# A change to a kernel

A Trainium2 kernel in Tile. Each change is traced through the code before it is run; then its result is given, and at the end why.

## The reference

~~~python
import jax, jax.numpy as jnp
from jax import lax
import numpy as np
D_MODEL = 1024
BATCH = 1
SEQ = 512
DEPTH = 2
CHUNK = 64
N_MIXERS = 2
N_A_LAYERS = (DEPTH + 1) // 2
N_B_LAYERS = DEPTH // 2
SGU_CHUNK = 2 * CHUNK
SGU_HALF = D_MODEL
SGU_GROUPS = 16
SGU_GROUP_DIM = SGU_HALF // SGU_GROUPS
RWKV_HEAD_DIM = 64
RWKV_HEADS = D_MODEL // RWKV_HEAD_DIM
DECAY_LORA = 64
AAA_LORA = 64
GATE_LORA = 160
GN_EPS = 64e-5
N_SHIFT_MIX = 6
FFN_DIM = 2816
CONV_WIDTH = 3
RMS_EPS = 1e-6
kernel_name = "hybrid_sgu_rwkv7_convffn_trunk"
def rms_norm(x, g):
    xf = x.astype(jnp.float32)
    y = xf * lax.rsqrt(jnp.mean(xf * xf, axis=-1, keepdims=True) + RMS_EPS)
    return (y * g.astype(jnp.float32)).astype(x.dtype)
def sgu_mixer(h, w_in, b_in, g_v, w_s, b_s, w_out):
    B, S, _ = h.shape
    z = jax.nn.gelu(h @ w_in + b_in, approximate=False)
    u, v = jnp.split(z, 2, axis=-1)
    v = rms_norm(v, g_v)
    n_blk = S // SGU_CHUNK
    v = v.reshape(B, n_blk, SGU_CHUNK, SGU_GROUPS, SGU_GROUP_DIM)
    causal = jnp.tril(jnp.ones((SGU_CHUNK, SGU_CHUNK), dtype=bool))
    w_causal = jnp.where(causal[None], w_s, 0)
    v = jnp.einsum('gts,bnsgc->bntgc', w_causal, v) + b_s.T[None, None, :, :, None]
    y = u * v.reshape(B, S, SGU_HALF)
    return y @ w_out
def token_shift(x):
    return jnp.pad(x, ((0, 0), (1, 0), (0, 0)))[:, :-1]
def wkv7_scan(r, w, k, v, a, b):
    B, S, H, N = r.shape
    def step(state, inp):
        r_t, w_t, k_t, v_t, a_t, b_t = inp
        sa = jnp.einsum('bhvk,bhk->bhv', state, a_t)
        state = (state * w_t[:, :, None, :]
                 + sa[..., None] * b_t[:, :, None, :]
                 + v_t[..., None] * k_t[:, :, None, :])
        y_t = jnp.einsum('bhvk,bhk->bhv', state, r_t)
        return state, y_t
    xs = tuple(jnp.swapaxes(t, 0, 1) for t in (r, w, k, v, a, b))
    s0 = jnp.zeros((B, H, N, N), jnp.float32)
    _, ys = lax.scan(step, s0, xs)
    return jnp.swapaxes(ys, 0, 1)
def rwkv7_mixer(h, mu, w_r, w_k, w_v, w_o, w0, w1, w2, a0, a1, a2,
                g1, g2, k_k, k_a, r_k, ln_w, ln_b):
    B, S, D = h.shape
    H, N = RWKV_HEADS, RWKV_HEAD_DIM
    f32 = jnp.float32
    xx = token_shift(h) - h
    xr = h + xx * mu[0]
    xw = h + xx * mu[1]
    xk = h + xx * mu[2]
    xv = h + xx * mu[3]
    xa = h + xx * mu[4]
    xg = h + xx * mu[5]
    r = xr @ w_r
    k = xk @ w_k
    v = xv @ w_v
    w = -jax.nn.softplus(-(w0 + jnp.tanh(xw @ w1) @ w2)) - 0.5
    a = jax.nn.sigmoid(a0 + (xa @ a1) @ a2)
    g = jax.nn.sigmoid(xg @ g1) @ g2
    def heads(t):
        return t.reshape(B, S, H, N).astype(f32)
    kk = heads(k * k_k)
    kk = kk * lax.rsqrt(jnp.maximum(jnp.sum(kk * kk, -1, keepdims=True), 1e-24))
    k = k * (1 + (a - 1) * k_a)
    r_h, k_h, v_h, a_h = heads(r), heads(k), heads(v), heads(a)
    decay = jnp.exp(-jnp.exp(heads(w)))
    y = wkv7_scan(r_h, decay, k_h, v_h, -kk, kk * a_h)
    mean = jnp.mean(y, -1, keepdims=True)
    var = jnp.mean(jnp.square(y - mean), -1, keepdims=True)
    y = ((y - mean) * lax.rsqrt(var + GN_EPS)).reshape(B, S, D)
    y = y * ln_w.astype(f32) + ln_b.astype(f32)
    bonus = jnp.sum(r_h * k_h * r_k.astype(f32), -1, keepdims=True) * v_h
    y = (y + bonus.reshape(B, S, D)).astype(h.dtype)
    return (y * g) @ w_o
def conv_ffn(h, w_up, conv_w, conv_b, w_down):
    S = h.shape[1]
    z = h @ w_up
    zp = jnp.pad(z, ((0, 0), (CONV_WIDTH - 1, 0), (0, 0)))
    z = sum(zp[:, j:j + S] * conv_w[j] for j in range(CONV_WIDTH)) + conv_b
    gate, val = jnp.split(z, 2, axis=-1)
    return (jax.nn.silu(gate) * val) @ w_down
def setup_inputs(seed: int = 0) -> dict:
    key = jax.random.key(seed)
    ks = iter(jax.random.split(key, 40))
    f32 = jnp.float32
    def nrm(shape, scale):
        return jax.random.normal(next(ks), shape, f32) * scale
    def gain(shape):
        return 1.0 + 0.05 * jax.random.normal(next(ks), shape, f32)
    D, NA, NB = D_MODEL, N_A_LAYERS, N_B_LAYERS
    H2, F2 = 2 * SGU_HALF, 2 * FFN_DIM
    return {
        "x": nrm((BATCH, SEQ, D), 1.0),
        "norm_mix_g": gain((DEPTH, D)),
        "norm_ffn_g": gain((DEPTH, D)),
        "norm_final_g": gain((D,)),
        "sgu_w_in": nrm((NA, D, H2), D ** -0.5),
        "sgu_b_in": nrm((NA, H2), 0.02),
        "sgu_g_v": gain((NA, SGU_HALF)),
        "sgu_w_s": nrm((NA, SGU_GROUPS, SGU_CHUNK, SGU_CHUNK), 0.5 * SGU_CHUNK ** -0.5),
        "sgu_b_s": gain((NA, SGU_GROUPS, SGU_CHUNK)),
        "sgu_w_out": nrm((NA, SGU_HALF, D), SGU_HALF ** -0.5),
        "rwkv_mu": jax.random.uniform(next(ks), (NB, N_SHIFT_MIX, D), f32),
        "rwkv_w_r": nrm((NB, D, D), D ** -0.5),
        "rwkv_w_k": nrm((NB, D, D), D ** -0.5),
        "rwkv_w_v": nrm((NB, D, D), D ** -0.5),
        "rwkv_w_o": nrm((NB, D, D), D ** -0.5),
        "rwkv_w0": jax.random.uniform(next(ks), (NB, D), f32, minval=-6.0, maxval=-1.0),
        "rwkv_w1": nrm((NB, D, DECAY_LORA), 0.1 * D ** -0.5),
        "rwkv_w2": nrm((NB, DECAY_LORA, D), 0.1 * DECAY_LORA ** -0.5),
        "rwkv_a0": nrm((NB, D), 0.1),
        "rwkv_a1": nrm((NB, D, AAA_LORA), 0.1 * D ** -0.5),
        "rwkv_a2": nrm((NB, AAA_LORA, D), 0.1 * AAA_LORA ** -0.5),
        "rwkv_g1": nrm((NB, D, GATE_LORA), D ** -0.5),
        "rwkv_g2": nrm((NB, GATE_LORA, D), GATE_LORA ** -0.5),
        "rwkv_k_k": 0.85 + 0.05 * jax.random.normal(next(ks), (NB, D), f32),
        "rwkv_k_a": gain((NB, D)),
        "rwkv_r_k": nrm((NB, RWKV_HEADS, RWKV_HEAD_DIM), 0.1),
        "rwkv_ln_w": gain((NB, D)),
        "rwkv_ln_b": nrm((NB, D), 0.02),
        "ffn_w_up": nrm((DEPTH, D, F2), D ** -0.5),
        "ffn_conv_w": nrm((DEPTH, CONV_WIDTH, F2), CONV_WIDTH ** -0.5),
        "ffn_conv_b": nrm((DEPTH, F2), 0.02),
        "ffn_w_down": nrm((DEPTH, FFN_DIM, D), FFN_DIM ** -0.5),
    }
def reference(x, norm_mix_g, norm_ffn_g, norm_final_g,
              sgu_w_in, sgu_b_in, sgu_g_v, sgu_w_s, sgu_b_s, sgu_w_out,
              rwkv_mu, rwkv_w_r, rwkv_w_k, rwkv_w_v, rwkv_w_o,
              rwkv_w0, rwkv_w1, rwkv_w2, rwkv_a0, rwkv_a1, rwkv_a2,
              rwkv_g1, rwkv_g2, rwkv_k_k, rwkv_k_a, rwkv_r_k, rwkv_ln_w, rwkv_ln_b,
              ffn_w_up, ffn_conv_w, ffn_conv_b, ffn_w_down):
    h = x
    for i in range(DEPTH):
        hn = rms_norm(h, norm_mix_g[i])
        j = i // N_MIXERS
        if i % N_MIXERS == 0:
            h = h + sgu_mixer(hn, sgu_w_in[j], sgu_b_in[j], sgu_g_v[j],
                              sgu_w_s[j], sgu_b_s[j], sgu_w_out[j])
        else:
            h = h + rwkv7_mixer(hn, rwkv_mu[j], rwkv_w_r[j], rwkv_w_k[j], rwkv_w_v[j], rwkv_w_o[j],
                                rwkv_w0[j], rwkv_w1[j], rwkv_w2[j],
                                rwkv_a0[j], rwkv_a1[j], rwkv_a2[j],
                                rwkv_g1[j], rwkv_g2[j], rwkv_k_k[j], rwkv_k_a[j], rwkv_r_k[j],
                                rwkv_ln_w[j], rwkv_ln_b[j])
        h = h + conv_ffn(rms_norm(h, norm_ffn_g[i]), ffn_w_up[i], ffn_conv_w[i],
                         ffn_conv_b[i], ffn_w_down[i])
    return rms_norm(h, norm_final_g)
_drawn_inputs = setup_inputs
def setup_inputs(seed=0):
    import zlib
    import numpy as np
    out = dict(_drawn_inputs(seed))
    spreads = {}
    factors = {'sgu_b_in': 3.023,
     'sgu_g_v': 4.26,
     'rwkv_w1': 8.0,
     'rwkv_w2': 8.0,
     'rwkv_a0': 3.486,
     'rwkv_a1': 8.0,
     'rwkv_a2': 8.0,
     'rwkv_ln_w': 2.834,
     'rwkv_ln_b': 8.0,
     'ffn_conv_b': 2.958}
    for name, (base, spread) in spreads.items():
        noise = np.random.default_rng([zlib.crc32(name.encode()), seed]).standard_normal(out[name].shape)
        drawn = base * np.exp(spread * noise) if base else spread * noise
        out[name] = __import__('jax').numpy.asarray(drawn.astype(out[name].dtype))
    for name, factor in factors.items():
        out[name] = (out[name] * factor).astype(out[name].dtype)
    return out
~~~

## The kernel

This version passes the check below. Parts that the changes do not touch are left out, as marked.

~~~python
import math
from contextlib import ExitStack
import numpy as np
import concourse.bacc as bacc
import concourse.bass as bass
import concourse.tile as tile
from concourse import mybir
from concourse.bass_utils import run_bass_kernel_spmd
F32 = mybir.dt.float32
F32R = mybir.dt.float32r
AF = mybir.ActivationFunctionType
ALU = mybir.AluOpType
AX = mybir.AxisListType
PSUM = bass.MemoryType.PSUM
DRAM = bass.MemoryType.DRAM
P = 128
D = 1024
KT = 8
T = 512
NF = 22
C = 64
NCH = T // C
RMS_EPS = 1e-6
GN_EPS = 64e-5
C1 = -0.5 * math.exp(-0.5)
RATES = ((1.0, 6), (1.2, 6, 0.5), (1, 1, 0.8))
BANKS = dict(mm=3, aux=3, e=1, us=1)
PARAMS = [
    ("norm_mix_g", 16), ("norm_ffn_g", 16), ("norm_final_g", 8), ("b_u", 8), ("mu", 48),
    ("w0", 8), ("a0", 8), ("k_k", 8), ("k_a", 8), ("r_k", 8), ("ln_w", 8), ("ln_b", 8),
    ("conv_w", 264), ("conv_b", 88),
]
POFF, _o = {}, 0
for _n, _c in PARAMS:
    POFF[_n] = _o
    _o += _c
NPAR = _o
COFF = dict(ident=0, bones=128, center=256, masks=384, smask=512, causal=768, blk2=896, one=898)
NCST = 899
def constants():
    c = np.zeros((P, NCST), np.float32)
    i = np.arange(P)
    same = (i[:, None] // C) == (i[None, :] // C)
    c[:, 0:128] = np.eye(P)
    c[:, 128:256] = same
    c[:, 256:384] = np.eye(P) - same / C
    s, t = (i % C)[:, None], np.arange(C)[None, :]
    c[:, 384:448] = s < t
    c[:, 448:512] = s <= t
    c[:, 512:768] = (np.arange(256) % C != 0)[None, :]
    c[:, 768:896] = i[:, None] <= i[None, :]
    c[:, 896:898] = (i[:, None] // C) == np.arange(2)[None, :]
    c[:, 898] = 1.0
    return c
def layout(inp):
    f = {k: np.asarray(v) for k, v in inp.items()}
    def cols(a):
        return a.reshape(-1, P).T
    def tile_m(w):
        k, m = w.shape
        return w.reshape(k // P, P, m // P, P).transpose(2, 1, 0, 3).reshape(m // P, P, (k // P) * P)
    def tile_k(w):
        n = w.shape[1] // 512
        return w.reshape(4, 2, P, n, 512).transpose(3, 0, 2, 1, 4).reshape(n, 4, P, 1024)
    a = {}
    a["xT"] = f["x"][0].T.reshape(KT, P, T)
# ... lines 67 to 79 left out
    a["wk"] = tile_m(f["rwkv_w_k"][0])
    a["wo"] = tile_m(f["rwkv_w_o"][0])
    l1 = [f[n][0].reshape(KT, P, 64).transpose(1, 0, 2) for n in ("rwkv_w1", "rwkv_a1")]
    g1 = f["rwkv_g1"][0].reshape(KT, P, 160).transpose(1, 0, 2)
# ... lines 84 to 95 left out
    a["cst"] = constants()
    return {k: np.ascontiguousarray(v) for k, v in a.items()}
class Emit:
    def __init__(self, ctx, tc, A, out):
        self.tc, self.nc, self.A, self.out = tc, tc.nc, A, out
        nc = tc.nc
        self.gp = gp = ctx.enter_context(tc.tile_pool(name="gp", bufs=1))
        self.wp = ctx.enter_context(tc.tile_pool(name="wp", bufs=2))
        self.xr = ctx.enter_context(tc.tile_pool(name="xring", bufs=1))
        self.cst = gp.tile([P, NCST], F32, name="cst")
        self.par = gp.tile([P, NPAR], F32, name="par")
        self.hz = [gp.tile([P, T + 1], F32, name=f"h{k}") for k in range(KT)]
# ... lines 108 to 114 left out
        self.ps = ctx.enter_context(tc.tile_pool(name="ps", bufs=1, space=PSUM))
        self.n = self.turn = 0
        self.x = []
    def c(self, name, w, rows=slice(0, P)):
        return self.cst[rows, COFF[name]:COFF[name] + w]
    def p(self, name, j):
        o = POFF[name] + j
        return self.par[:, o:o + 1]
    def uid(self, s):
        self.n += 1
        return f"{s}_{self.n}"
    def acc(self, tag=None):
        if tag is None:
            self.turn = 1 - self.turn
            tag = ("mm", "aux")[self.turn]
        return self.ps.tile([P, T], F32, tag=tag, bufs=BANKS[tag], name=self.uid(tag))
    def dense_steps(self, acc, w, xs, c0=0, step=2):
        for k in range(0, len(xs), step):
            self.dense(acc, w, xs[k:k + step], first=k == 0, last=k + step >= len(xs), c0=c0 + k * P)
            yield
    def split(self, pool, src, shape, tag, bufs=None, scale=None, rows=None, lo_eng=None):
        nc = self.nc
        hi = pool.tile(shape, F32R, tag=tag + "h", bufs=bufs, name=self.uid(tag + "h"))
        lo = pool.tile(shape, F32R, tag=tag + "l", bufs=bufs, name=self.uid(tag + "l"))
        r = slice(0, P) if rows is None else slice(0, rows)
        n = src.shape[-1]
        if scale is None:
            nc.scalar.copy(hi[r, :n], src)
            (lo_eng or nc.vector).tensor_tensor(lo[r, :n], src, hi[r, :n].bitcast(F32), ALU.subtract)
        else:
            nc.scalar.activation(hi[r, :n], src, AF.Copy, scale=scale)
            nc.vector.scalar_tensor_tensor(lo[r, :n], src, scale, hi[r, :n].bitcast(F32), ALU.mult, ALU.subtract)
        return hi, lo
    def weights(self, src, n=1024, rows=P, part=512):
        w = self.wp.tile([P, 1024], F32, tag="w32", bufs=2, name=self.uid("w32"))
        self.nc.sync.dma_start(w[:rows, :n], src)
        return part, [self.split(self.wp, w[:rows, c:min(c + part, n)], [P, 512], "w", bufs=3, rows=rows)
                      for c in range(0, n, part)]
    @staticmethod
    def wcols(w, c, n, rows=slice(None)):
        part, t = w
        i, o = divmod(c, part)
        return t[i][0][rows, o:o + n], t[i][1][rows, o:o + n]
    def mm3(self, acc, w, x, first, last):
        mm = self.nc.tensor.matmul
        (wh, wl), (xh, xl) = w, x
        mm(acc, wh, xh, start=first, stop=False)
        mm(acc, wh, xl, start=False, stop=False)
        mm(acc, wl, xh, start=False, stop=last)
    def dense(self, acc, w, xs, ncol=P, first=True, last=True, c0=0):
        for k, x in enumerate(xs):
            self.mm3(acc, self.wcols(w, c0 + k * ncol, ncol), x, first and k == 0, last and k == len(xs) - 1)
    def operand(self, src, scale=None, lo_eng=None):
        return self.split(self.xr, src, [P, T], "mx", bufs=10, scale=scale, lo_eng=lo_eng)
    def absorb(self, k, gain):
        nc = self.nc
        if k == 0:
            self.x = []
        if gain is not None:
            self.x.append(self.operand(self.h[k], scale=self.p(*gain[:1], gain[1] + k)))
        if k == 0:
            self.ss = self.gp.tile([P, T], F32, tag="ss", bufs=1, name=self.uid("ss"))
            nc.scalar.activation(self.ss, self.h[k], AF.Square)
        else:
            sq = self.gp.tile([P, T], F32, tag="sq", bufs=2, name=self.uid("sq"))
            nc.scalar.activation(sq, self.h[k], AF.Square)
            (nc.vector if k == KT - 1 else nc.gpsimd).tensor_tensor(self.ss, self.ss, sq, ALU.add)
    def rstd(self):
# ... lines 183 to 186 left out
        r = self.gp.tile([P, 4], F32, tag="rt", bufs=1, name=self.uid("rt"))
# ... lines 188 to 192 left out
        rb = self.gp.tile([P, T], F32, tag="rb", bufs=1, name=self.uid("rb"))
        nc.scalar.copy(rb, z)
        return r, rb
    def rsqrt(self, pool, out, src, scale, eps):
        nc = self.nc
        n = src.shape[-1]
        m = pool.tile([P, n], F32, tag=f"rs{n}", bufs=2, name=self.uid("rs"))
        nc.vector.tensor_scalar(m, src, scale, eps, ALU.mult, ALU.add)
        nc.gpsimd.tensor_tensor(out, m, self.mhalf.to_broadcast([P, n]), ALU.pow)
    def sgu(self, gain):
        nc, tc, A = self.nc, self.tc, self.A
        with ExitStack() as ctx:
            sp = ctx.enter_context(tc.tile_pool(name="sgu", bufs=1))
            x = self.x
            r, rb = self.rstd()
            bvg = sp.tile([P, 2, D], F32, name="bvg")
            nc.sync.dma_start(bvg, A["bvg"].unsqueeze(0).to_broadcast([P, 2, D]))
            bs = sp.tile([P, KT, P], F32, name="bs")
# ... lines 211 to 213 left out
            ws = sp.tile([P, 16, P], F32, name="ws")
# ... lines 215 to 218 left out
            vt = [sp.tile([P, D], F32, name=f"vt{b}") for b in range(4)]
            ssv = sp.tile([P, 2, 4], F32, name="ssv")
            junk = sp.tile([P, 512], F32, name="junk")
# ... lines 222 to 236 left out
            sv = sp.tile([P, 4], F32, name="sv")
            rv = sp.tile([P, 4], F32, name="rv")
# ... lines 239 to 243 left out
            for m in range(KT):
# ... lines 245 to 247 left out
                u = sp.tile([P, T], F32, tag="u", bufs=3, name=self.uid("u"))
# ... lines 249 to 256 left out
                t = sp.tile([P, T], F32, tag="sg", bufs=2, name=self.uid("sg"))
# ... lines 258 to 267 left out
    def ffn(self, l, gain):
        nc, tc, A = self.nc, self.tc, self.A
        with ExitStack() as ctx:
            fp = ctx.enter_context(tc.tile_pool(name=f"ffn{l}", bufs=1))
            x = self.x
            _, rb = self.rstd()
            zs = [fp.tile([P, T + 2], F32, name=f"z{i}") for i in range(4)]
# ... lines 275 to 278 left out
            def cw(j, i):
                return self.p("conv_w", (l * 3 + j) * 44 + i)
            for j in range(NF):
                cv = []
                for i in (j, NF + j):
# ... lines 284 to 289 left out
                    c = fp.tile([P, T], F32, tag="cv", bufs=4, name=self.uid("cv"))
# ... lines 291 to 304 left out
    def final(self, gain):
        nc, tc = self.nc, self.tc
        with ExitStack() as ctx:
            fp = ctx.enter_context(tc.tile_pool(name="fin", bufs=1))
            _, rb = self.rstd()
            for k in range(KT):
                o = fp.tile([P, T], F32, tag="o", bufs=3, name=self.uid("o"))
                nc.vector.scalar_tensor_tensor(o, self.h[k], self.p("norm_final_g", k), rb, ALU.mult, ALU.mult)
                nc.sync.dma_start(self.out[k], o)
    def dump(self, gain):
        for k in range(KT):
            self.nc.sync.dma_start(self.out[k], self.h[k])
    def rwkv(self, gain):
        nc, tc, A = self.nc, self.tc, self.A
        V, S, G = nc.vector, nc.scalar, nc.gpsimd
        with ExitStack() as ctx:
            r = self.r = type("Rwkv", (), {})()
            dp = r.dp = ctx.enter_context(tc.tile_pool(name="rdram", bufs=1, space=DRAM))
            r.hd = [dp.tile([P, T], F32, name=f"hd{p}") for p in range(KT)]
            r.gd = [dp.tile([4, P, T], F32, name=f"gd{g}") for g in range(2)]
            r.std = dp.tile([NCH, P, KT, 2, P], F32, name="std")
            r.lpd = dp.tile([NCH, 2, KT, C, P], F32, name="lpd")
            r.btd = dp.tile([NCH, P, KT, 2, C], F32, name="btd")
            r.vtd = dp.tile([NCH, P, KT, C], F32, name="vtd")
            rp = ctx.enter_context(tc.tile_pool(name="rw", bufs=1))
            dpar = rp.tile([P, 6, KT], F32, name="dpar")
            omu = rp.tile([P, 48], F32, name="omu")
            r.gc = rp.tile([P, KT, NCH], F32, name="gc")
            r.rt = [rp.tile([P, 4, T], F32, name=f"rt{g}") for g in range(2)]
            def pr(name):
                return self.par[:, POFF[name]:POFF[name] + KT]
# ... lines 336 to 343 left out
            xp = ctx.enter_context(tc.tile_pool(name="mix", bufs=1))
            r.lr = [xp.tile([P, T], F32R, name="lrh"), xp.tile([P, T], F32R, name="lrl")]
            def mix(i, k):
                j = i * KT + k
                t = xp.tile([P, T], F32, tag="mt", bufs=2, name=self.uid("mt"))
                S.activation(t, self.hz[k][:, 0:T], AF.Copy, scale=self.p("mu", j))
                V.scalar_tensor_tensor(t, self.h[k], omu[:, j:j + 1], t, ALU.mult, ALU.add)
                return self.operand(t, lo_eng=G)
            r.mix = mix
            with ExitStack() as actx:
                self.rwkv_first(r, omu, actx.enter_context(tc.tile_pool(name="first", bufs=1)))
            self.rwkv_main(r, ctx, gain)
    def rwkv_first(self, r, omu, ep):
        nc, A = self.nc, self.A
        V, S, G = nc.vector, nc.scalar, nc.gpsimd
# ... lines 359 to 361 left out
        def tmp(tag, bufs, w=T):
            return ep.tile([P, w], F32, tag=tag, bufs=bufs, name=self.uid(tag))
        def lowrank(src, n, scales, rows=P):
            w32 = self.wp.tile([P, 1024], F32, tag="w32", bufs=2, name=self.uid("w32"))
            nc.sync.dma_start(w32[:, 0:KT * n], src)
            wk = w32[:, 0:KT * n].rearrange("p (k j c) -> p k j c", k=KT, j=len(scales))
            for j, sc in enumerate(scales):
                V.tensor_tensor(wk[:, :, j], wk[:, :, j], sc.unsqueeze(2).to_broadcast([P, KT, n // len(scales)]), ALU.mult)
            w = 512, [self.split(self.wp, w32[:, c:c + 512], [P, 512], "w", bufs=3) for c in range(0, KT * n, 512)]
            a = self.acc()
            self.dense(a[0:n], w, hx, ncol=n)
            return a[0:n]
        lw = [lowrank(A["l1"], P, [f[:, :, 1], f[:, :, 4]]) for f in (om, mu)]
        _, rb = self.rstd()
        def shifted(now, before, n):
            t, u = tmp("lt", 2), tmp("lu", 2, T + 1)
            G.memset(u[:, 0:1], 0.0)
            V.tensor_tensor(t[0:n], now, rb[0:n], ALU.mult)
            V.tensor_tensor(u[0:n, 1:], before, rb[0:n], ALU.mult)
            G.tensor_tensor(t[0:n], t[0:n], u[0:n, 0:T], ALU.add)
            return t
# ... lines 383 to 422 left out
    def rwkv_main(self, r, ctx, gain):
        nc, tc, A = self.nc, self.tc, self.A
        V, S, G = nc.vector, nc.scalar, nc.gpsimd
        h0, h1 = slice(0, 64), slice(64, 128)
        H = (h0, h1)
        std, lpd, btd, vtd, rt, gc, dq = r.std, r.lpd, r.btd, r.vtd, r.rt, r.gc, r.dq
        U = 4
        W2 = U * C
        ip = ctx.enter_context(tc.tile_pool(name="invert", bufs=1))
        ctx = ctx.enter_context(ExitStack())
        ep = ctx.enter_context(tc.tile_pool(name="pairs", bufs=1))
        def tile_(shape, tag, bufs):
            return ep.tile(shape, F32, tag=tag, bufs=bufs, name=self.uid(tag))
        def tmp(tag, bufs, w=W2):
            return tile_([P, w], tag, bufs)
        def c3(t):
            return t.rearrange("p (c t) -> p c t", t=C)
        def bc(t, n):
            return t.unsqueeze(2).to_broadcast([t.shape[0], t.shape[1], n])
        ks, xk, xv, done, vdone = {}, [], [], set(), set()
        l2 = [ep.tile([P, D], F32R, name=f"l2{t}") for t in "hl"]
        w32 = self.wp.tile([P, 1024], F32, tag="w32", bufs=2, name=self.uid("w32"))
# ... lines 445 to 449 left out
        def keys():
            xk.extend(r.mix(2, k) for k in range(KT))
            for m in range(KT):
                w = self.weights(A["wk"][m])
                a = self.acc("mm")
                yield from self.dense_steps(a, w, xk)
                ks[m] = tmp("key", KT, T)
                S.copy(ks[m], a)
                yield
        def values():
            for j in range(2):
                xv.extend(r.mix(3, k) for k in range(4 * j, 4 * j + 4))
                yield
            for m in range(KT):
                g, i = divmod(m, 4)
                w = self.weights(A["wv"][m])
                a = self.acc("mm")
                yield from self.dense_steps(a, w, xv)
                v = tmp("v", 2, T)
                S.copy(v, a)
                vt = tile_([P, NCH, C], "vt", 2)
                q = self.acc("mm")
                for b in range(4):
                    nc.tensor.matmul(q[:, b * P:(b + 1) * P], v[:, b * P:(b + 1) * P], self.c("center", P),
                                     start=True, stop=True)
                q4 = q.rearrange("p (b h f) -> p b h f", b=4, h=2)
                for hd in range(2):
                    for par in range(2):
                        S.copy(vt[H[1 - hd], par::2, :], q4[H[par], :, hd, :])
                nc.sync.dma_start(vtd[:, :, m].rearrange("c p f -> p c f"), vt)
                while m not in done:
                    yield
                q = self.acc("mm")
                nc.tensor.matmul(q, self.c("bones", P), rt[g][:, i, :], start=True, stop=True)
                b = rt[g][:, i, :]
                V.tensor_tensor(b, q, v, ALU.mult)
                S.activation(b, b, AF.Identity, bias=self.p("ln_b", m))
                vdone.add(m)
                yield
        def decay(p, hf, u):
            cols, ch = slice(hf * W2, (hf + 1) * W2), slice(hf * U, (hf + 1) * U)
            k = ks[p][:, cols]
            th, u.ta = tmp("t1", 3), tmp("t1", 3)
            for j, x in enumerate((th, u.ta)):
                a = self.acc(("e", "us")[j])
                self.mm3(a[:, 0:W2], [t[H[j], p * P:(p + 1) * P] for t in l2], [t[H[j], cols] for t in r.lr], True, True)
                S.activation(x, a[:, 0:W2], AF.Tanh, scale=0.5, bias=dq(j, p))
            u.kn = tmp("t4", 4)
            S.activation(u.kn, k, AF.Copy, scale=dq(2, p))
            V.tensor_scalar(th, th, 1.0, None, ALU.add)
            yield
            cum = tmp("t2", 2)
            V.tensor_tensor_scan(cum, self.c("smask", W2), th, 0.0, ALU.mult, ALU.add)
            u.gt = tile_([P, U, C + 1], "gt", 2)
            G.memset(u.gt[:, :, 0:1], 1.0)
            S.activation(u.gt[:, :, 1:], c3(cum), AF.Exp, scale=C1)
            u.ei = tmp("t3", 2)
            S.activation(u.ei, cum, AF.Exp, scale=-C1)
            V.tensor_copy(gc[:, p, ch], u.gt[:, :, C])
            yield
            sq = tmp("t2", 2)
            S.activation(sq, u.kn, AF.Square)
            q = self.acc("aux")
            for b in range(U // 2):
                nc.tensor.matmul(q[:, 2 * b:2 * b + 2], sq[:, b * P:(b + 1) * P], self.c("blk2", 2),
                                 start=True, stop=True)
            u.n2 = tile_([P, 2, U], "n2", 2)
            G.memset(u.n2, 1.0)
            for hd in range(2):
                for par in range(2):
                    V.tensor_scalar(u.n2[H[hd], hd, par::2], q[H[par], hd:U:2], 1e-24, None, ALU.max)
            V.reciprocal(u.n2, u.n2)
            yield
        def pair(p, hf, u):
            g, i = divmod(p, 4)
            cols, ch = slice(hf * W2, (hf + 1) * W2), slice(hf * U, (hf + 1) * U)
            k, rr = ks[p][:, cols], rt[g][:, i, cols]
            gt, ei, kn, n2 = u.gt, u.ei, u.kn, u.n2
            ar = tile_([P, U, 2, C], "ar", 2)
            G.tensor_tensor(ar[:, :, 0, :], c3(kn), gt[:, :, 0:C], ALU.mult)
            G.tensor_tensor(ar[:, :, 1, :], c3(rr), gt[:, :, 1:], ALU.mult)
            for hd in range(2):
                nc.sync.dma_start(std[ch, H[hd], p, hd, :].rearrange("c p t -> p c t"),
                                  ar[H[hd]].rearrange("p c a t -> p c (a t)"))
            kp = tmp("t4", 4)
            V.tensor_scalar(kp, u.ta, dq(4, p), dq(5, p), ALU.mult, ALU.add)
            G.tensor_tensor(kp, kp, k, ALU.mult)
            bk = tile_([P, U, 3, C], "bk", 2)
            V.scalar_tensor_tensor(u.ta, u.ta, 1.0, ei, ALU.add, ALU.mult)
            V.scalar_tensor_tensor(bk[:, :, 0, :], c3(kn), -0.5, c3(u.ta), ALU.mult, ALU.mult)
            S.copy(bk[:, :, 2, :], bk[:, :, 0, :])
            G.tensor_tensor(bk[:, :, 1, :], c3(kp), c3(ei), ALU.mult)
            V.scalar_tensor_tensor(rr, rr, self.p("r_k", p), kp, ALU.mult, ALU.mult)
            yield
            masks = self.c("masks", P)
            for hd in range(2):
                def bkc(c):
                    return bk[H[hd], c, hd:hd + 2, :].rearrange("p a t -> p (a t)")
                q = self.acc("aux").rearrange("p (c t) -> p c t", t=P)
                for c in range(U):
                    nc.tensor.matmul(q[:, c, :], bkc(c), ar[H[hd], c].rearrange("p a t -> p (a t)"), start=True, stop=True)
                lq = tile_([P, U, P], "lq", 3)
                for c in range(U):
                    V.scalar_tensor_tensor(lq[:, c, :], q[:, c, :], n2[:, hd, c:c + 1], masks, ALU.mult, ALU.mult)
                nc.sync.dma_start(lpd[ch, hd, p].rearrange("c s t -> s c t"), lq[H[hd]])
                nc.sync.dma_start(std[ch, H[1 - hd], p, hd, :].rearrange("c p t -> p c t"), lq[H[1 - hd]])
                yield
            be = tile_([P, U, 3, C], "bk", 2)
            G.tensor_tensor(be.rearrange("p c a t -> p c (a t)"), bk.rearrange("p c a t -> p c (a t)"),
                            bc(gc[:, p, ch], 3 * C), ALU.mult)
            bt = tile_([P, U, 2, C], "bt", 2)
            q = self.acc("aux").rearrange("p (h c t) -> p h c t", h=2, t=C)
            for hd in range(2):
                for c in range(U):
                    nc.tensor.transpose(q[:, hd, c, :], be[H[hd], c, hd:hd + 2, :].rearrange("p a t -> p (a t)"),
                                        self.c("ident", P)[H[hd], H[hd]])
                V.tensor_tensor(bt[:, :, hd, :], q[:, hd], bc(n2[:, hd, :], C), ALU.mult)
            nc.sync.dma_start(btd[ch, :, p].rearrange("c p a t -> p c (a t)"), bt.rearrange("p c a t -> p c (a t)"))
            yield
        def pairs(hf):
            def start(p):
                while p not in ks:
                    next(kg)
                units[p] = type("Unit", (), {})()
                return decay(p, hf, units[p])
            units = {}
            yield from start(0)
            for p in range(KT):
                nxt = start(p + 1) if p + 1 < KT else iter(())
                for _ in pair(p, hf, units[p]):
                    next(nxt, None)
                    yield
                yield from nxt
                if hf == 1:
                    done.add(p)
        def invert(hf):
            ld = lpd[hf * U:(hf + 1) * U].rearrange("c h p s t -> (c h p) s t")
            tn_d = r.dp.tile([64, 32, 32], F32, name=self.uid("tnd"))
            li, tt = ip.tile([P, 32, 32], F32, tag="li", bufs=1, name=self.uid("li")), ip.tile([P, 32, 32], F32, tag="tt", bufs=1, name=self.uid("tt"))
            pr = ip.tile([P, 272], F32, tag="pr", bufs=1, name=self.uid("pr"))
            G.memset(tt, 0.0)
            G.memset(tt.rearrange("p s t -> p (s t)")[:, 0:1024:33], 1.0)
            B = (slice(0, 32), slice(32, 64))
            for b in range(2):
                nc.sync.dma_start(li[H[b]], ld[:, B[b], B[b]])
            yield
            for j in range(31):
                ni, nj = 31 - j, j + 1
                a = li[:, j, j + 1:32].unsqueeze(1).to_broadcast([P, nj, ni])
                b = tt[:, 0:nj, j].unsqueeze(2).to_broadcast([P, nj, ni])
                q = pr[:, 0:ni * nj].rearrange("p (c i) -> p c i", i=ni)
                V.tensor_tensor(q, a, b, ALU.mult)
                V.tensor_tensor(tt[:, 0:nj, j + 1:32], tt[:, 0:nj, j + 1:32], q, ALU.add)
                if j % 4 == 3:
                    yield
            tn = li[h0]
            S.copy(tn, tt[h0].rearrange("p s t -> p t s"))
            nc.sync.dma_start(tn_d, tn)
            for b in range(2):
                nc.sync.dma_start(ld[:, B[b], B[b]], tt[H[b]])
            yield
            m1, m2 = ip.tile([P, 2, 16, 32], F32, tag="m1", bufs=1, name=self.uid("m1")), ip.tile([P, 2, 16, 32], F32, tag="m2", bufs=1, name=self.uid("m2"))
            for q in range(4):
                rows, un = slice(32 * q, 32 * q + 32), slice(16 * q, 16 * q + 16)
                nc.sync.dma_start(m1[rows, 0], ld[un, B[0], B[1]].rearrange("u s t -> s u t"))
                nc.sync.dma_start(m1[rows, 1], tn_d[un].rearrange("u s t -> s u t"))
                nc.sync.dma_start(m2[rows, 0], ld[un, B[1], B[1]].rearrange("u s t -> s u t"))
            yield
            for a, x, y, o in ((m1, m1[:, 0], m1[:, 1], m2[:, 1]), (m2, m2[:, 1], m2[:, 0], m1[:, 0])):
                ps = self.acc("aux").rearrange("p (u t) -> p u t", t=32)
                for u in range(16):
                    for q in range(4):
                        rows = slice(32 * q, 32 * q + 32)
                        nc.tensor.matmul(ps[rows, u, :], x[rows, u, :], y[rows, u, :], start=True, stop=True,
                                         tile_position=(32 * q, 32 * q))
                S.copy(o, ps)
                yield
            for q in range(4):
                rows, un = slice(32 * q, 32 * q + 32), slice(16 * q, 16 * q + 16)
                nc.sync.dma_start(ld[un, B[0], B[1]].rearrange("u s t -> s u t"), m1[rows, 0])
            yield
        chunks, outs = {}, {}
        def load(c):
            st, pt = tile_([P, KT, 2, P], "st", 2), tile_([P, KT, P], "pt", 2)
            bt, vu = tile_([P, KT, 2, C], "cbt", 2), tile_([P, KT, 2, C], "vu", 2)
            nc.sync.dma_start(st, std[c])
            for hd in range(2):
                nc.sync.dma_start(vu[H[1 - hd], :, hd, :], vtd[c, H[1 - hd]])
                nc.sync.dma_start(pt[H[hd]], lpd[c, hd].rearrange("p s t -> s p t"))
                if c == 0:
                    G.memset(vu[H[hd], :, hd, :], 0.0)
            nc.sync.dma_start(bt, btd[c])
            chunks[c] = st, pt, bt, vu
        def scan(g):
            ps = slice(4 * g, 4 * g + 4)
            ih = [(i, 4 * g + i, hd) for i in range(4) for hd in range(2)]
            y = None
            for c in range(NCH):
                last = c == NCH - 1
                if g == 0:
                    if c == 0:
                        load(0)
                    if not last:
                        load(c + 1)
                st, pt, bt, vu = chunks[c]
                if c % 2 == 0:
                    y = tile_([P, 4, 2, C], "y", 4)
                us = self.acc(("us", "mm")[g]).rearrange("p (a i f) -> p a i f", a=2, i=4)
                e = self.acc(("e", "mm")[g]).rearrange("p (a i f) -> p a i f", a=2, i=4)
                for i, p, hd in ih:
                    nc.tensor.matmul(us[H[hd], 0, i, :], st[:, p, hd, 0:C], vu[:, p, hd, :], start=True, stop=True)
                wt = tile_([P, 4, C], "wt", 4)
                V.tensor_copy(wt, us[:, 0])
                if not last:
                    s0 = tile_([P, 4, C], "wt", 4)
                    for hd in range(2):
                        G.tensor_tensor(s0[H[hd]], vu[H[hd], ps, hd, :], bc(gc[H[hd], ps, c], C), ALU.mult)
                yield
                for n, (i, p, hd) in enumerate(ih):
                    nc.tensor.matmul(e[H[hd], 0, i, :], st[:, p, hd, C:P], vu[:, p, hd, :],
                                     start=i == 0, stop=False, skip_group_check=True)
                for i, p, hd in ih:
                    nc.tensor.matmul(us[H[hd], 1, i, :], pt[H[hd], p, 0:C], wt[H[hd], i, :], start=True, stop=True)
                V.tensor_copy(vu[h0, ps, 0, :], us[h0, 1])
                S.copy(vu[h1, ps, 1, :], us[h1, 1])
                yield
                if not last:
                    for i, p, hd in ih:
                        nc.tensor.matmul(us[H[hd], 0, i, :], bt[:, p, hd, :], vu[:, p, hd, :], start=True, stop=True)
                    nvu = chunks[c + 1][3]
                    for hd in range(2):
                        V.tensor_tensor(nvu[H[hd], ps, hd, :], us[H[hd], 0], s0[H[hd]], ALU.add)
                for i, p, hd in ih:
                    nc.tensor.matmul(e[H[hd], 0, i, :], pt[H[hd], p, C:P], vu[H[hd], p, hd, :],
                                     start=False, stop=True, skip_group_check=True)
                for hd in range(2):
                    S.copy(y[H[c % 2], :, hd, :], e[H[hd], 0])
                yield
                if c % 2 == 1:
                    yield from finish(g, c // 2, y)
        def finish(g, b, y):
            y3 = y.rearrange("p i h f -> p (i h) f")
            gb = tile_([P, 4, P], "gb", 2)
            ts = slice(b * P, (b + 1) * P)
            nc.sync.dma_start(gb, r.gd[g][:, :, ts].rearrange("i p t -> p i t"))
            sq = tile_([P, 2 * 4, C], "ysq", 1)
            S.activation(sq, y3, AF.Square)
            ss, rs = tmp("gs", 2, 8), tmp("gr", 2, 8)
            V.tensor_reduce(ss, sq, AX.X, ALU.add)
            self.rsqrt(ep, rs, ss, 1.0 / C, GN_EPS)
            V.tensor_tensor(y3, y3, bc(rs, C), ALU.mult)
            yield
            q = self.acc("aux")
            for i in range(4):
                nc.tensor.transpose(q[:, i * P:(i + 1) * P], y[:, i].rearrange("p h f -> p (h f)"), self.c("ident", P))
            for i in range(4):
                o = rt[g][:, i, ts]
                V.scalar_tensor_tensor(o, q[:, i * P:(i + 1) * P], self.p("ln_w", 4 * g + i), o, ALU.mult, ALU.add)
            G.tensor_tensor(rt[g][:, :, ts], rt[g][:, :, ts], gb, ALU.mult)
            for i in range(4):
                p = 4 * g + i
                if b == 0:
                    outs[p] = [self.xr.tile([P, T], F32R, tag=t, bufs=10, name=self.uid(t)) for t in ("mxh", "mxl")]
                oh, ol = outs[p]
                S.copy(oh[:, ts], rt[g][:, i, ts])
                V.tensor_tensor(ol[:, ts], rt[g][:, i, ts], oh[:, ts].bitcast(F32), ALU.subtract)
            yield
        def chain(*gs):
            for x in gs:
                yield from x
        def lockstep(a, b):
            for _ in a:
                yield
                next(b, None)
                yield
            yield from b
        kg = keys()
        fill = chain(kg, values())
        self.weave(pairs(0), None, fill, *RATES[0])
        self.weave(pairs(1), invert(0), fill, *RATES[1])
        while KT - 1 not in vdone:
            next(fill)
        ctx.close()
        ep = ctx.enter_context(tc.tile_pool(name="scan", bufs=1))
        for k in range(KT):
            nc.sync.dma_start(self.h[k], r.hd[k])
        self.weave(lockstep(scan(0), scan(1)), invert(1), fill, *RATES[2])
        for m in range(KT):
            w = self.weights(A["wo"][m])
            a = self.acc()
            self.dense(a, w, [outs[p] for p in range(KT)])
            V.tensor_tensor(self.h[m], self.h[m], a, ALU.add)
            self.absorb(m, gain)
        ctx.close()
    def weave(self, main, side, fill, rate, lag, side_rate=0.5):
        tc, nc = self.tc, self.nc
        marks, due, side_due = [], 0.0, 0.0
        n0 = len(nc.cur_bb.bb.instructions)
        for _ in main:
            new = nc.cur_bb.bb.instructions[n0:]
            pe = [i for i in new if i.engine == mybir.EngineType.PE]
            marks.extend(pe[-1:] or marks[-1:])
            due += rate
            side_due += side_rate if side else 0
            while side_due >= 1:
                side_due -= 1
                next(side, None)
            while due >= 1:
                due -= 1
                if len(marks) > lag:
                    with tc.issue_after(marks[-1 - lag]):
                        next(fill, None)
                else:
                    next(fill, None)
            n0 = len(nc.cur_bb.bb.instructions)
        for _ in side or ():
            pass
def emit(tc, A, out, phases=("sgu", "ffn0", "rwkv", "ffn1", "final")):
    with ExitStack() as ctx:
        e = Emit(ctx, tc, A, out)
        e.mhalf = e.gp.tile([P, 1], F32, name="mhalf")
        tc.nc.gpsimd.memset(e.mhalf, -0.5)
        gains = dict(sgu=("norm_mix_g", 0), ffn0=("norm_ffn_g", 0), rwkv=("norm_mix_g", KT), ffn1=("norm_ffn_g", KT))
        for k in range(KT):
            e.absorb(k, gains.get(phases[0]))
        for i, ph in enumerate(phases):
            gain = gains.get(phases[i + 1]) if i + 1 < len(phases) else None
            if ph.startswith("ffn"):
                e.ffn(int(ph[3:]), gain)
            else:
                getattr(e, ph)(gain)
def kernel(**inputs):
    arrays = layout(inputs)
    nc = bacc.Bacc("TRN2", target_bir_lowering=False, num_devices=1)
    A = {k: nc.dram_tensor(f"in_{k}", v.shape, mybir.dt.from_np(v.dtype), kind="ExternalInput").ap()
         for k, v in arrays.items()}
    out = nc.dram_tensor("out_yT", (KT, P, T), F32, kind="ExternalOutput").ap()
    with tile.TileContext(nc) as tc:
        emit(tc, A, out)
    r = run_bass_kernel_spmd(nc, [{f"in_{k}": v for k, v in arrays.items()}], core_ids=[0])
    y = np.asarray(r.results[0]["out_yT"])
    return np.ascontiguousarray(y.reshape(D, T).T)[None]
~~~

## The check

Each version is built for the chip and then run in the instruction-level simulator with its race detector on. The run must end, and the outputs must be finite and agree with the reference within bounds. A version can fail by a data race, a semaphore race, a deadlock, NaN or inf, wrong values, a read of memory that it has not written, or a refusal by the build. The simulator fills memory that was never written with NaN and refuses most reads of bytes that still belong to an earlier tile. Tile gives a tile its slot at its first write; tiles of one tag take their slots in the order in which the code first writes them, while other ready work may be reordered; a deadlock over slots is found when the kernel is built. The race detector takes semaphore waits and drains, with what follows from them, as order. Queue order serves between TensorE's matmuls and transposes, except in the row-tile case below; on another engine it does not order a compute instruction's write after an earlier compute instruction's read, whatever the distance. It also counts as data races, when nothing orders them, two engines on one PSUM bank and 32-partition quadrant, reads included; two matmuls from different row tiles of one tiling mode into one bank and quadrant; and two Pool instructions in which different Q7 cores both read or both write the same 16 partitions, the cores being counted from each operand's start partition. A wait on an engine's compute instruction covers its earlier compute instructions. Most reads of SBUF or PSUM bytes last written under another tensor's name are refused, padding included.

## Change 1, to the kernel above

~~~diff
--- before.py
+++ after.py
@@ -23,7 +23,9 @@
 RMS_EPS = 1e-6
 GN_EPS = 64e-5
 C1 = -0.5 * math.exp(-0.5)
-RATES = ((1.0, 6), (1.2, 6, 0.5), (1, 1, 0.8))
+RATES = ((1.0, 6), (1.2, 6, 0.5), (1.5, 2, 1.0), (1, 1), (1.0, 2))
+LAG = 4
+VB = 8
 BANKS = dict(mm=3, aux=3, e=1, us=1)
 PARAMS = [
     ("norm_mix_g", 16), ("norm_ffn_g", 16), ("norm_final_g", 8), ("b_u", 8), ("mu", 48),
@@ -629,74 +631,78 @@
                 nc.sync.dma_start(ld[un, B[0], B[1]].rearrange("u s t -> s u t"), m1[rows, 0])
             yield
         chunks, outs = {}, {}
-        def load(c):
-            st, pt = tile_([P, KT, 2, P], "st", 2), tile_([P, KT, P], "pt", 2)
-            bt, vu = tile_([P, KT, 2, C], "cbt", 2), tile_([P, KT, 2, C], "vu", 2)
-            nc.sync.dma_start(st, std[c])
+        def load(g, c):
+            ps = slice(4 * g, 4 * g + 4)
+            st, pt = tile_([P, 4, 2, P], "st", 4), tile_([P, 4, P], "pt", 4)
+            bt, vu = tile_([P, 4, 2, C], "cbt", 4), tile_([P, 4, 2, C], "vu", 4)
+            nc.sync.dma_start(st, std[c][:, ps])
             for hd in range(2):
-                nc.sync.dma_start(vu[H[1 - hd], :, hd, :], vtd[c, H[1 - hd]])
-                nc.sync.dma_start(pt[H[hd]], lpd[c, hd].rearrange("p s t -> s p t"))
+                nc.sync.dma_start(vu[H[1 - hd], :, hd, :], vtd[c, H[1 - hd], ps])
+                nc.sync.dma_start(pt[H[hd]], lpd[c, hd, ps].rearrange("p s t -> s p t"))
                 if c == 0:
                     G.memset(vu[H[hd], :, hd, :], 0.0)
-            nc.sync.dma_start(bt, btd[c])
-            chunks[c] = st, pt, bt, vu
+            nc.sync.dma_start(bt, btd[c][:, ps])
+            chunks[g, c] = st, pt, bt, vu
         def scan(g):
-            ps = slice(4 * g, 4 * g + 4)
-            ih = [(i, 4 * g + i, hd) for i in range(4) for hd in range(2)]
-            y = None
+            ih = [(i, hd) for hd in range(2) for i in range(4)]
+            y, late = None, iter(())
             for c in range(NCH):
                 last = c == NCH - 1
-                if g == 0:
-                    if c == 0:
-                        load(0)
-                    if not last:
-                        load(c + 1)
-                st, pt, bt, vu = chunks[c]
+                if c == 0:
+                    load(g, 0)
+                st, pt, bt, vu = chunks.pop((g, c))
                 if c % 2 == 0:
                     y = tile_([P, 4, 2, C], "y", 4)
                 us = self.acc(("us", "mm")[g]).rearrange("p (a i f) -> p a i f", a=2, i=4)
                 e = self.acc(("e", "mm")[g]).rearrange("p (a i f) -> p a i f", a=2, i=4)
-                for i, p, hd in ih:
-                    nc.tensor.matmul(us[H[hd], 0, i, :], st[:, p, hd, 0:C], vu[:, p, hd, :], start=True, stop=True)
+                for i, hd in ih:
+                    nc.tensor.matmul(us[H[hd], 0, i, :], st[:, i, hd, 0:C], vu[:, i, hd, :], start=True, stop=True)
                 wt = tile_([P, 4, C], "wt", 4)
                 V.tensor_copy(wt, us[:, 0])
+                for i, hd in ih:
+                    nc.tensor.matmul(e[H[hd], 0, i, :], st[:, i, hd, C:P], vu[:, i, hd, :],
+                                     start=i == 0, stop=False, skip_group_check=True)
                 if not last:
                     s0 = tile_([P, 4, C], "wt", 4)
                     for hd in range(2):
-                        G.tensor_tensor(s0[H[hd]], vu[H[hd], ps, hd, :], bc(gc[H[hd], ps, c], C), ALU.mult)
-                yield
-                for n, (i, p, hd) in enumerate(ih):
-                    nc.tensor.matmul(e[H[hd], 0, i, :], st[:, p, hd, C:P], vu[:, p, hd, :],
-                                     start=i == 0, stop=False, skip_group_check=True)
-                for i, p, hd in ih:
-                    nc.tensor.matmul(us[H[hd], 1, i, :], pt[H[hd], p, 0:C], wt[H[hd], i, :], start=True, stop=True)
-                V.tensor_copy(vu[h0, ps, 0, :], us[h0, 1])
-                S.copy(vu[h1, ps, 1, :], us[h1, 1])
+                        G.tensor_tensor(s0[H[hd]], vu[H[hd], :, hd, :], bc(gc[H[hd], 4 * g:4 * g + 4, c], C), ALU.mult)
+                next(late, None)
+                yield
+                for i, hd in ih:
+                    nc.tensor.matmul(us[H[hd], 1, i, :], pt[H[hd], i, 0:C], wt[H[hd], i, :], start=True, stop=True)
+                V.tensor_copy(vu[h0, :, 0, :], us[h0, 1])
+                S.copy(vu[h1, :, 1, :], us[h1, 1])
+                next(late, None)
                 yield
                 if not last:
-                    for i, p, hd in ih:
-                        nc.tensor.matmul(us[H[hd], 0, i, :], bt[:, p, hd, :], vu[:, p, hd, :], start=True, stop=True)
-                    nvu = chunks[c + 1][3]
+                    load(g, c + 1)
+                    for i, hd in ih:
+                        nc.tensor.matmul(us[H[hd], 0, i, :], bt[:, i, hd, :], vu[:, i, hd, :], start=True, stop=True)
+                    nvu = chunks[g, c + 1][3]
                     for hd in range(2):
-                        V.tensor_tensor(nvu[H[hd], ps, hd, :], us[H[hd], 0], s0[H[hd]], ALU.add)
-                for i, p, hd in ih:
-                    nc.tensor.matmul(e[H[hd], 0, i, :], pt[H[hd], p, C:P], vu[H[hd], p, hd, :],
+                        V.tensor_tensor(nvu[H[hd], :, hd, :], us[H[hd], 0], s0[H[hd]], ALU.add)
+                for i, hd in ih:
+                    nc.tensor.matmul(e[H[hd], 0, i, :], pt[H[hd], i, C:P], vu[H[hd], i, hd, :],
                                      start=False, stop=True, skip_group_check=True)
                 for hd in range(2):
                     S.copy(y[H[c % 2], :, hd, :], e[H[hd], 0])
+                next(late, None)
                 yield
                 if c % 2 == 1:
-                    yield from finish(g, c // 2, y)
+                    late = finish(g, c // 2, y)
+            yield from late
         def finish(g, b, y):
             y3 = y.rearrange("p i h f -> p (i h) f")
             gb = tile_([P, 4, P], "gb", 2)
             ts = slice(b * P, (b + 1) * P)
             nc.sync.dma_start(gb, r.gd[g][:, :, ts].rearrange("i p t -> p i t"))
-            sq = tile_([P, 2 * 4, C], "ysq", 1)
+            sq = tile_([P, 2 * 4, C], "ysq", 2)
             S.activation(sq, y3, AF.Square)
+            yield
             ss, rs = tmp("gs", 2, 8), tmp("gr", 2, 8)
             V.tensor_reduce(ss, sq, AX.X, ALU.add)
             self.rsqrt(ep, rs, ss, 1.0 / C, GN_EPS)
+            yield
             V.tensor_tensor(y3, y3, bc(rs, C), ALU.mult)
             yield
             q = self.acc("aux")
@@ -717,29 +723,55 @@
         def chain(*gs):
             for x in gs:
                 yield from x
-        def lockstep(a, b):
-            for _ in a:
+        def project(g):
+            for m in range(KT):
+                w = self.weights(A["wo"][m][:, 512 * g:512 * g + 512], n=512)
+                a = self.acc("mm")
+                yield from self.dense_steps(a, w, [outs[4 * g + i] for i in range(4)])
+                V.tensor_tensor(self.h[m], self.h[m], a, ALU.add)
+                if g == 1:
+                    self.absorb(m, gain)
+        def take(gen, n):
+            for _ in range(n):
+                if next(gen, self) is self:
+                    return
+                yield
+        def lockstep(a, b, n):
+            for _ in range(n):
+                next(a, None)
                 yield
                 next(b, None)
                 yield
-            yield from b
         kg = keys()
         fill = chain(kg, values())
         self.weave(pairs(0), None, fill, *RATES[0])
-        self.weave(pairs(1), invert(0), fill, *RATES[1])
-        while KT - 1 not in vdone:
+        inv = invert(0)
+        self.weave(pairs(1), inv, fill, *RATES[1])
+        for _ in inv:
+            pass
+        while VB - 1 not in vdone:
             next(fill)
-        ctx.close()
-        ep = ctx.enter_context(tc.tile_pool(name="scan", bufs=1))
+        if VB == KT:
+            ctx.close()
+            ep = ctx.enter_context(tc.tile_pool(name="scan", bufs=1))
+        s0, s1, inv = scan(0), scan(1), invert(1)
+        n = 3 * LAG - 1
+        self.weave(take(s0, n), inv, fill, *RATES[2])
+        for _ in inv:
+            pass
+        for _ in fill:
+            pass
         for k in range(KT):
             nc.sync.dma_start(self.h[k], r.hd[k])
-        self.weave(lockstep(scan(0), scan(1)), invert(1), fill, *RATES[2])
-        for m in range(KT):
-            w = self.weights(A["wo"][m])
-            a = self.acc()
-            self.dense(a, w, [outs[p] for p in range(KT)])
-            V.tensor_tensor(self.h[m], self.h[m], a, ALU.add)
-            self.absorb(m, gain)
+        self.weave(lockstep(s0, s1, 3 * (NCH - LAG) + 4), None, iter(()), *RATES[3])
+        for _ in s0:
+            pass
+        p0 = project(0)
+        self.weave(s1, None, p0, *RATES[4])
+        for _ in p0:
+            pass
+        for _ in project(1):
+            pass
         ctx.close()
     def weave(self, main, side, fill, rate, lag, side_rate=0.5):
         tc, nc = self.tc, self.nc
@@ -762,8 +794,6 @@
                 else:
                     next(fill, None)
             n0 = len(nc.cur_bb.bb.instructions)
-        for _ in side or ():
-            pass
 def emit(tc, A, out, phases=("sgu", "ffn0", "rwkv", "ffn1", "final")):
     with ExitStack() as ctx:
         e = Emit(ctx, tc, A, out)
~~~

### Trace

1. The hunks in order.
 - `RATES` grows to five entries; `LAG = 4` and `VB = 8` are new.
 - `load(g, c)`: tags "st", "pt", "cbt", "vu" go from 2 full-width slots to 4 half-width ones, keyed `chunks[g, c]`.
 - `scan`: `ih` becomes hd-outer, the first `e` matmuls move before the first yield, `load` moves to the third segment, and `finish` runs as `late`.
 - `finish`: "ysq" gets 2 slots and there are two more yields.
 - `project`, `take` and a counted `lockstep` are added. The drain of `side` leaves `weave`. The `h` reload moves, and the output projection is split by g.

2. Driver, first half. `VB - 1` is 7 = `KT - 1`, so all `values()` units finish before the scan, as before. `VB == KT` holds, so the pairs pool closes and the scan pool opens. Every weave lost its drain: who finishes `invert(0)`? `for _ in inv: pass` does, right after the second weave. In weave one, side is None. `*RATES[3]` and `*RATES[4]` give rate and lag only, which fits the signature.

3. Step count of s0. A scan yields 3 × 8 = 24 times, plus the yields of the last `late`. `finish` has four yields (after sq, after rsqrt, after the multiply, at the end), giving 28. `take(s0, 11)` stops after chunk 3's second yield (3·3 + 2).
 - Does any read of chunks 4..7 precede `invert(1)`'s writes? `load(g, c + 1)` stands in the third segment, so `load(0, 4)` is step 12. `for _ in inv` is emitted before that. Chunks 0..3 come from `invert(0)`, already drained. Code order is right, and Tile tracks `lpd` as a tile.

4. Lockstep runs 3·4 + 4 = 16 pairs. s0 takes steps 12..27 and `for _ in s0` takes the 28th, which holds the transposes and `S.copy(oh[:, ts], ...)` for b = 3. s1 reaches step 16, chunk 5's first segment. `project(0)` is then created: outs[0..3] are complete over all four `ts`. `project(1)` runs after s1 is exhausted by the weave and p0 is drained, so outs[4..7] are complete too.

5. `late` pacing. Created after chunk 1's third yield, it gets three nexts in chunk 2 and its fourth in chunk 3's first segment. Chunk 3 ends with a replacement: is anything of the old one lost? Six nexts were available and four suffice to execute the body, so nothing is dropped. The last one is run by `yield from late`.

6. `load` shapes. `std[c][:, ps]` is [128,4,2,128] into `st`. `vtd[c, H, ps]` is [64,4,64] into `vu[H[1 - hd], :, hd, :]`. `lpd[c, hd, ps]` is [4,64,128], rearranged to [64,4,128], into `pt[H[hd]]`. `btd[c][:, ps]` is [128,4,2,64]. All match. Is `vu` written everywhere? Off-diagonal halves come by DMA. Diagonal halves come from the memset at c = 0 and otherwise from `V.tensor_tensor(nvu[...], us[H[hd], 0], s0[H[hd]], ALU.add)`, which covers all four i. Yes.

7. Slots in the scan pool, per group.
 - Load sets: two live (c and c+1), hence four of four.
 - "wt": wt and s0, four in all.
 - "y": pair b is read up to chunk 2b+3's first segment, and y of b+2 appears at chunk 2b+4. Two live per group, four of four.
 - "gb": one per running `finish`, two of two. "ysq", "gs" and "gr" likewise.
 With s0 four chunks ahead, does the order of first writes block? Sets go a0..a4, b0, b1 or a5, and so on. Each new set needs an older set whose last access was emitted earlier. The same holds for y: a0, a1, a2, b0, a3, with a0 finished before a2's first write. No cycle.

8. Space. st 4×4096, pt 4×2048, cbt 4×2048 and vu 4×2048 equal the old totals. "ysq" adds 2 KiB. The scan pool is about 60 KiB; the pairs pool whose space it takes, by its printed tags, is about 65 KiB. It fits.

9. PSUM flags. With hd outer, the `e` matmuls run hd 0, i 0..3, then hd 1, i 0..3, with `start=i == 0`. The Trainium skill's PSUM page states that a first matmul clears the bits of the whole bank over the quadrants it writes. h0 is cleared at (0,0) and h1 at (0,1), each before its other columns, which then overwrite. The later `pt` matmuls with `start=False` add. `us` is another bank, so its `start=True` does not reach these bits. Values hold.

10. Order of data within a chunk. The `e` matmuls and `s0` read the old `vu` before `V.tensor_copy(vu[h0, :, 0, :], us[h0, 1])` and the ScalarE copy overwrite it in segment two. The `bt` and second `e` matmuls read the new `vu`. Same dependence as before.

11. Bank conflicts. V reads `us[h0, 1]` and S reads `us[h1, 1]`: different quadrants. The `bt` matmuls read all partitions of `vu`, so they wait on both copies before rewriting `us`. Row tiles: within the scan, `pt[H[hd]]` writes only `H[hd]`, so a quadrant never sees both 64-row tiles; the scan's other matmuls into these banks use all 128 rows.

12. "mm" banks (3). In lockstep, only s1's us and e use them. With `project(0)` a third is added. `a` of m+1 is taken after `V.tensor_tensor(self.h[m], self.h[m], a, ALU.add)` of m in code. us and e of chunk c+1 follow chunk c's last reads. Trial: us5, e5, a0, us6, e6, a1, a2. At most three are live, and every release comes earlier in the code. `issue_after` adds edges only to earlier PE instructions, so no reversed edge arises.

13. `project` operands. `A["wo"][m][:, 512 * g:512 * g + 512]` holds k = 4g..4g+3 by `tile_m`. `weights(..., n=512)` writes and splits only columns 0..511. `dense_steps` uses c0 = 0 and 256, with first at k = 0 and last at k = 2, so `wcols` stays in block 0. The unwritten half of w32 is not read.

14. "mx" slots (10). xv is done before outs; eight outs are live until p0 finishes. In `project(1)` four outs remain, and `absorb` asks for x0..x7. Six fit, and x6 needs outs[4] or a sibling released, whose last use is m = 7's matmul. Does that matmul need x6? It reads weights and outs and writes a bank; none depends on x6. Tile may schedule that other ready work, and the old loop asked for more (x2 already waited). No deadlock follows.

15. `h`. The reload from `r.hd` now follows the first scan weave. Readers of `h` before it are the `mix` calls, all finished. Both projections add onto the reloaded value, and `absorb` runs only at g == 1, after the second add. Two fp32 partial sums differ from one only by rounding.

16. Pool operands. The memsets and `s0` products work on the same halves `H[hd]` for vu, so the same cores return to the same partitions. `gb`, `gr` and `rt` stay full height. The `s0` inputs share a start partition, and no Pool operand is in PSUM.

17. Weighing. No printed line shows an unordered access, an unwritten read or a slot cycle. The riskiest new access is `load(0, 4)` against `invert(1)`'s writes of `lpd`; `n = 3 * LAG - 1` with `for _ in inv` closes it. Second is "mm" with three live tiles, closed by step 12. The forecast is a pass, with residual risk in slot scheduling.

Verdict before the run: it passes the check (chance of passing: 85 in 100).

### Result

The version passed the check.

## Why change 1 passed

A near version gave wrong values:

~~~text
output 0 (1, 512, 1024): relative error 8.955e-01 (under 2e-2 is asked for); farthest at (0, 141, 857): -2.1891849040985107 for 2.638639211654663
~~~

From that version to this one:

~~~diff
--- before.py
+++ after.py
@@ -651,6 +651,4 @@
                 if c == 0:
                     load(g, 0)
-                if not last:
-                    load(g, c + 1)
                 st, pt, bt, vu = chunks.pop((g, c))
                 if c % 2 == 0:
@@ -662,4 +660,7 @@
                 wt = tile_([P, 4, C], "wt", 4)
                 V.tensor_copy(wt, us[:, 0])
+                for i, hd in ih:
+                    nc.tensor.matmul(e[H[hd], 0, i, :], st[:, i, hd, C:P], vu[:, i, hd, :],
+                                     start=i == 0, stop=False, skip_group_check=True)
                 if not last:
                     s0 = tile_([P, 4, C], "wt", 4)
@@ -672,10 +673,8 @@
                 V.tensor_copy(vu[h0, :, 0, :], us[h0, 1])
                 S.copy(vu[h1, :, 1, :], us[h1, 1])
-                for i, hd in ih:
-                    nc.tensor.matmul(e[H[hd], 0, i, :], st[:, i, hd, C:P], vu[:, i, hd, :],
-                                     start=i == 0, stop=False, skip_group_check=True)
                 next(late, None)
                 yield
                 if not last:
+                    load(g, c + 1)
                     for i, hd in ih:
                         nc.tensor.matmul(us[H[hd], 0, i, :], bt[:, i, hd, :], vu[:, i, hd, :], start=True, stop=True)
@@ -757,5 +756,5 @@
             ep = ctx.enter_context(tc.tile_pool(name="scan", bufs=1))
         s0, s1, inv = scan(0), scan(1), invert(1)
-        n = 3 * LAG
+        n = 3 * LAG - 1
         self.weave(take(s0, n), inv, fill, *RATES[2])
         for _ in inv:
~~~

The change holds where it could most easily break, the double use of `vu[H[hd], :, hd, :]`. That block first holds the chunk's incoming state; `V.tensor_copy(vu[h0, :, 0, :], us[h0, 1])` and `S.copy(vu[h1, :, 1, :], us[h1, 1])` then replace it. The first `e` product needs the old content, so the passing version emits it right after `wt`, before those copies.

The near version emitted it after them. Tile keeps code order on a tile, so every `e` multiplied the state columns `st[:, i, hd, C:P]` by the replaced block: finite, ordered, wrong.

The message fits: the farthest point, position 141, lies in chunk 2 (128 to 191).

The near version had a second fault. `load(g, c + 1)` stood in the first segment, so `load(0, 4)` ran at step 10, after nine of `invert(1)`'s thirteen segments and before its off-diagonal write to `ld`. Chunk 4 starts at position 256 and the model is causal, so this cannot explain 141. No run isolates it. Here `load(0, 4)` is step 12, and `n = 3 * LAG - 1` stops at 11, before the drain of `inv`.

On a chip. No chip run of this version is shown, and a pass in the simulator leaves that open.

The trace in hindsight. The forecast was right. Step 10 decided it, with step 3 closing the second hazard; its counts (11 steps taken, `load(0, 4)` at 12, 28 in all) recount correctly.

Step 7 is false in "a0, a1, a2, b0, a3". `y` is first written in a third segment: b0 at step 3 of `s1`, paired with step 14 of `s0`; a2 at step 15. The order is a0, a1, b0, a2, b1, a3. Its conclusion stands, since a0's last read is at step 10. Step 11 is loose: the `bt` matmuls of one hd read only `vu[:, i, hd, :]`, which just one of the two copies writes; that same copy is the one that reads the quadrants of `us` they rewrite, so its conclusion stands too.

Step 14 leaned on the scheduler taking the last `m`'s matmuls ahead of the waiting x6; the build's success settles that, and the slot doubt of step 17. Step 13 used `tile_m`, which is printed.

To carry over. When matmuls are moved within a loop that overwrites an operand tile in place, check on which side of the overwrite each read must stand. When a prefetch or step count moves, recount the step at which its first load of late-written data is emitted.
